# First-block value projection on raw gained input with late token scaling, and K-outer weight slots for the value and memory projections

A Trainium2 kernel in Tile, reviewed for correctness before it was run.

## The reference

~~~python
import jax, jax.numpy as jnp
from jax import lax
import numpy as np
D_MODEL = 1024
BATCH = 1
SEQ = 2048
DEPTH = 2
N_MEM = 256
HEAD_DIM = 64
EPS = 1e-6
A_HEADS = 8
A_WIDTH = A_HEADS * HEAD_DIM
CHUNK = 128
POOL_WINDOWS = (2, 4, 8, 16)
B_GROUPS = len(POOL_WINDOWS)
B_GROUP_DIM = 128
B_WIDTH = B_GROUPS * B_GROUP_DIM
C_Q_HEADS = 8
C_KV_HEADS = 2
C_GROUP = C_Q_HEADS // C_KV_HEADS
C_Q_WIDTH = C_Q_HEADS * HEAD_DIM
C_KV_WIDTH = C_KV_HEADS * HEAD_DIM
WINDOW = 128
BLOCK = 128
D_WIDTH = 512
CONV_WIDTH = 31
M_HEADS = 4
M_WIDTH = M_HEADS * HEAD_DIM
OUT_WIDTH = A_WIDTH + B_WIDTH + M_WIDTH
EVEN_SIZES = (A_WIDTH, A_WIDTH, A_WIDTH, B_WIDTH, B_WIDTH, M_WIDTH, M_WIDTH)
ODD_SIZES = (C_Q_WIDTH, C_KV_WIDTH, C_KV_WIDTH, C_Q_WIDTH, D_WIDTH, D_WIDTH, D_WIDTH, M_WIDTH, M_WIDTH)
EVEN_IN = sum(EVEN_SIZES)
ODD_IN = sum(ODD_SIZES)
N_EVEN = (DEPTH + 1) // 2
N_ODD = DEPTH // 2
kernel_name = "hybrid_gmlp_pool_swa_conv_memory_trunk"
def _split(z, sizes):
    idx = list(np.cumsum(sizes)[:-1])
    return jnp.split(z, idx, axis=-1)
def rms_norm(x, g):
    xf = x.astype(jnp.float32)
    y = xf * lax.rsqrt(jnp.mean(xf * xf, axis=-1, keepdims=True) + EPS)
    return (y * g.astype(jnp.float32)).astype(x.dtype)
def layer_norm(x, g, b):
    xf = x.astype(jnp.float32)
    mu = jnp.mean(xf, axis=-1, keepdims=True)
    xc = xf - mu
    y = xc * lax.rsqrt(jnp.mean(xc * xc, axis=-1, keepdims=True) + EPS)
    return (y * g.astype(jnp.float32) + b.astype(jnp.float32)).astype(x.dtype)
def chunked_sgu(u, v, ln_g, ln_b, w_s, b_s):
    bn, s, _ = u.shape
    nc = s // CHUNK
    vn = layer_norm(v, ln_g, ln_b).reshape(bn, nc, CHUNK, A_HEADS, HEAD_DIM)
    mask = jnp.tril(jnp.ones((CHUNK, CHUNK), dtype=bool))[None]
    w = jnp.where(mask, w_s, jnp.zeros_like(w_s)).astype(vn.dtype)
    sg = jnp.einsum('hts,bnshd->bnthd', w, vn) + b_s.T.astype(vn.dtype)[None, None, :, :, None]
    return u * sg.reshape(bn, s, A_WIDTH)
def multiscale_pool(xb, w_g, scale):
    bn, s, _ = xb.shape
    xg = xb.reshape(bn, s, B_GROUPS, B_GROUP_DIM)
    xf = xg.astype(jnp.float32)
    c = jnp.cumsum(xf, axis=1)
    t = jnp.arange(s)
    outs = []
    for g, w in enumerate(POOL_WINDOWS):
        cg = c[:, :, g]
        prev = jnp.pad(cg, ((0, 0), (w, 0), (0, 0)))[:, :s]
        cnt = jnp.minimum(t + 1, w).astype(jnp.float32)[None, :, None]
        outs.append((cg - prev) / cnt)
    pooled = jnp.stack(outs, axis=2)
    diff = (pooled - xf).astype(xb.dtype)
    y = jnp.einsum('bsgc,gcd->bsgd', diff, w_g)
    return y.reshape(bn, s, B_WIDTH) * scale
def swa_sink_attention(q, k, v, qn, kn, sink):
    bn, s, _ = q.shape
    nb = s // BLOCK
    q = rms_norm(q.reshape(bn, s, C_Q_HEADS, HEAD_DIM), qn)
    k = rms_norm(k.reshape(bn, s, C_KV_HEADS, HEAD_DIM), kn)
    v = v.reshape(bn, s, C_KV_HEADS, HEAD_DIM)
    qb = q.reshape(bn, nb, BLOCK, C_KV_HEADS, C_GROUP, HEAD_DIM)
    def band(z):
        zb = z.reshape(bn, nb, BLOCK, C_KV_HEADS, HEAD_DIM)
        prev = jnp.pad(zb, ((0, 0), (1, 0), (0, 0), (0, 0), (0, 0)))[:, :nb]
        return jnp.concatenate([prev, zb], axis=2)
    kb, vb = band(k), band(v)
    sc = jnp.einsum('bnqkgd,bnskd->bnkgqs', qb, kb).astype(jnp.float32) * (HEAD_DIM ** -0.5)
    qi = jnp.arange(BLOCK)[:, None]
    kj = jnp.arange(2 * BLOCK)[None, :]
    rel = qi + BLOCK - kj
    key_abs = jnp.arange(nb)[:, None] * BLOCK + jnp.arange(2 * BLOCK)[None, :] - BLOCK
    valid = ((rel >= 0) & (rel < WINDOW))[None] & (key_abs >= 0)[:, None, :]
    sc = jnp.where(valid[None, :, None, None], sc, jnp.finfo(jnp.float32).min)
    sk = sink.astype(jnp.float32).reshape(C_KV_HEADS, C_GROUP)[None, None, :, :, None]
    m = jnp.maximum(jnp.max(sc, axis=-1), sk)
    p = jnp.exp(sc - m[..., None])
    denom = jnp.sum(p, axis=-1) + jnp.exp(sk - m)
    p = (p / denom[..., None]).astype(vb.dtype)
    o = jnp.einsum('bnkgqs,bnskd->bnqkgd', p, vb)
    return o.reshape(bn, s, C_Q_WIDTH)
def conformer_conv(a, b, dw, dw_b, ln_g, ln_b, pw):
    h = a * jax.nn.sigmoid(b)
    h = lax.conv_general_dilated(h, dw[:, None, :].astype(h.dtype), window_strides=(1,),
                                 padding=[(CONV_WIDTH - 1, 0)],
                                 dimension_numbers=('NWC', 'WIO', 'NWC'),
                                 feature_group_count=D_WIDTH) + dw_b
    h = jax.nn.silu(layer_norm(h, ln_g, ln_b))
    return h @ pw
def memory_attention(q, mem_n, w_kv, qn, kn):
    bn, s, _ = q.shape
    q = rms_norm(q.reshape(bn, s, M_HEADS, HEAD_DIM), qn)
    k, v = jnp.split(mem_n @ w_kv, 2, axis=-1)
    k = rms_norm(k.reshape(bn, N_MEM, M_HEADS, HEAD_DIM), kn)
    v = v.reshape(bn, N_MEM, M_HEADS, HEAD_DIM)
    sc = jnp.einsum('bshd,bmhd->bhsm', q, k).astype(jnp.float32) * (HEAD_DIM ** -0.5)
    p = jax.nn.softmax(sc, axis=-1).astype(v.dtype)
    o = jnp.einsum('bhsm,bmhd->bshd', p, v)
    return o.reshape(bn, s, M_WIDTH)
def setup_inputs(seed: int = 0) -> dict:
    key = jax.random.key(seed)
    ks = jax.random.split(key, 32)
    nrm = lambda k, shape, s: jax.random.normal(k, shape, jnp.float32) * s
    gain = lambda k, shape: 1.0 + 0.02 * jax.random.normal(k, shape, jnp.float32)
    return {
        "x": nrm(ks[0], (BATCH, SEQ, D_MODEL), 1.0),
        "mem": nrm(ks[1], (BATCH, N_MEM, D_MODEL), 1.0),
        "norm_g": gain(ks[2], (DEPTH, D_MODEL)),
        "mem_norm_g": gain(ks[3], (D_MODEL,)),
        "w_mem_kv": nrm(ks[4], (DEPTH, D_MODEL, 2 * M_WIDTH), D_MODEL ** -0.5),
        "m_qnorm": gain(ks[5], (DEPTH, HEAD_DIM)),
        "m_knorm": gain(ks[6], (DEPTH, HEAD_DIM)),
        "w_in_even": nrm(ks[7], (N_EVEN, D_MODEL, EVEN_IN), D_MODEL ** -0.5),
        "w_out_even": nrm(ks[8], (N_EVEN, OUT_WIDTH, D_MODEL), 0.5 * OUT_WIDTH ** -0.5),
        "a_ln_g": gain(ks[9], (N_EVEN, A_WIDTH)),
        "a_ln_b": nrm(ks[10], (N_EVEN, A_WIDTH), 0.02),
        "a_ws": nrm(ks[11], (N_EVEN, A_HEADS, CHUNK, CHUNK), CHUNK ** -0.5),
        "a_bs": gain(ks[12], (N_EVEN, A_HEADS, CHUNK)),
        "b_w": nrm(ks[13], (N_EVEN, B_GROUPS, B_GROUP_DIM, B_GROUP_DIM), B_GROUP_DIM ** -0.5),
        "b_scale": gain(ks[14], (N_EVEN, B_WIDTH)),
        "w_in_odd": nrm(ks[15], (N_ODD, D_MODEL, ODD_IN), D_MODEL ** -0.5),
        "w_out_odd": nrm(ks[16], (N_ODD, OUT_WIDTH, D_MODEL), 0.5 * OUT_WIDTH ** -0.5),
        "c_qnorm": gain(ks[17], (N_ODD, HEAD_DIM)),
        "c_knorm": gain(ks[18], (N_ODD, HEAD_DIM)),
        "c_sink": nrm(ks[19], (N_ODD, C_Q_HEADS), 1.0),
        "d_dw": nrm(ks[20], (N_ODD, CONV_WIDTH, D_WIDTH), CONV_WIDTH ** -0.5),
        "d_dw_b": nrm(ks[21], (N_ODD, D_WIDTH), 0.02),
        "d_ln_g": gain(ks[22], (N_ODD, D_WIDTH)),
        "d_ln_b": nrm(ks[23], (N_ODD, D_WIDTH), 0.02),
        "d_pw": nrm(ks[24], (N_ODD, D_WIDTH, D_WIDTH), D_WIDTH ** -0.5),
    }
def reference(x, mem, norm_g, mem_norm_g, w_mem_kv, m_qnorm, m_knorm,
              w_in_even, w_out_even, a_ln_g, a_ln_b, a_ws, a_bs, b_w, b_scale,
              w_in_odd, w_out_odd, c_qnorm, c_knorm, c_sink,
              d_dw, d_dw_b, d_ln_g, d_ln_b, d_pw):
    mem_n = rms_norm(mem, mem_norm_g)
    h = x
    for layer in range(DEPTH):
        i = layer // 2
        xn = rms_norm(h, norm_g[layer])
        if layer % 2 == 0:
            z = xn @ w_in_even[i]
            u, v, ga, xb, gb, qm, gm = _split(z, EVEN_SIZES)
            ya = chunked_sgu(u, v, a_ln_g[i], a_ln_b[i], a_ws[i], a_bs[i]) * jax.nn.silu(ga)
            yb = multiscale_pool(xb, b_w[i], b_scale[i]) * jax.nn.silu(gb)
            ym = memory_attention(qm, mem_n, w_mem_kv[layer], m_qnorm[layer], m_knorm[layer]) * jax.nn.silu(gm)
            y = jnp.concatenate([ya, yb, ym], axis=-1) @ w_out_even[i]
        else:
            z = xn @ w_in_odd[i]
            qc, kc, vc, gc, da, db, gd, qm, gm = _split(z, ODD_SIZES)
            yc = swa_sink_attention(qc, kc, vc, c_qnorm[i], c_knorm[i], c_sink[i]) * jax.nn.silu(gc)
            yd = conformer_conv(da, db, d_dw[i], d_dw_b[i], d_ln_g[i], d_ln_b[i], d_pw[i]) * jax.nn.silu(gd)
            ym = memory_attention(qm, mem_n, w_mem_kv[layer], m_qnorm[layer], m_knorm[layer]) * jax.nn.silu(gm)
            y = jnp.concatenate([yc, yd, ym], axis=-1) @ w_out_odd[i]
        h = h + y
    return h
_first_inputs = setup_inputs
def setup_inputs(seed=0):
    import zlib
    import numpy as np
    out = dict(_first_inputs(seed))
    spreads = {}
    factors = {'mem': 3.146,
     'norm_g': 6.094,
     'mem_norm_g': 8.0,
     'w_mem_kv': 3.006,
     'm_qnorm': 8.0,
     'm_knorm': 8.0,
     'a_ln_g': 25.854,
     'a_ln_b': 25.456,
     'a_bs': 8.0,
     'b_scale': 8.0,
     'c_qnorm': 44.499,
     'c_knorm': 45.921,
     'c_sink': 64.0,
     'd_dw_b': 64.0,
     'd_ln_g': 64.0,
     'd_ln_b': 64.0}
    for name, (base, spread) in spreads.items():
        noise = np.random.default_rng([zlib.crc32(name.encode()), seed]).standard_normal(out[name].shape)
        drawn = base * np.exp(spread * noise) if base else spread * noise
        out[name] = __import__('jax').numpy.asarray(drawn.astype(out[name].dtype))
    for name, factor in factors.items():
        out[name] = (out[name] * factor).astype(out[name].dtype)
    return out
_narrow_inputs = setup_inputs
def setup_inputs(seed=0):
    out = dict(_narrow_inputs(seed))
    wider = {'a_bs': 5.02,
     'b_scale': 5.68,
     'c_qnorm': 7.68,
     'c_knorm': 7.49,
     'd_ln_g': 9.29,
     'd_ln_b': 9.87}
    for name, times in wider.items():
        mean = out[name].mean()
        out[name] = (mean + times * (out[name] - mean)).astype(out[name].dtype)
    return out
_drawn_inputs = setup_inputs
def setup_inputs(seed=0):
    import zlib
    import numpy as np
    out = dict(_drawn_inputs(seed))
    spreads = {}
    factors = {}
    for name, (base, spread) in spreads.items():
        noise = np.random.default_rng([zlib.crc32(name.encode()), seed]).standard_normal(out[name].shape)
        drawn = base * np.exp(spread * noise) if base else spread * noise
        out[name] = __import__('jax').numpy.asarray(drawn.astype(out[name].dtype))
    for name, factor in factors.items():
        out[name] = (out[name] * factor).astype(out[name].dtype)
    return out
~~~

## The kernel before

This version passed the check below.

Parts that the change does not touch are left out, as marked.

~~~python
from contextlib import ExitStack, contextmanager
import numpy as np
import concourse.bass as bass
import concourse.tile as tile
from concourse import mybir
from concourse.masks import make_identity
from concourse._compat import with_exitstack
F32 = mybir.dt.float32
F32R = mybir.dt.float32r
AF = mybir.ActivationFunctionType
ALU = mybir.AluOpType
AX = mybir.AxisListType
ET = mybir.EngineType
PSUM = bass.MemoryType.PSUM
P = 128
S = 2048
D = 1024
TB = 512
NB = S // TB
NT = TB // P
KC = D // P
EPS = 1e-6
NEG = -1e30
AHEAD = 400
TAPS = 31
HALO = TAPS - 1
WINDOWS = (2, 4, 8, 16)
_KEPT = (("ng0", 8), ("ng1", 8), ("alng", 4), ("dwb", 4), ("dlg", 4), ("dlb", 4), ("sink", 8),
         ("upp", P), ("turned", P), ("invc", 64), ("bones", 2))
_ONCE = (("mg", 8), ("alnb", 4), ("bsc", 4), ("dw", 4 * TAPS), ("mq0", 64), ("mk0", 64), ("mq1", 64), ("mk1", 64),
         ("cq", 64), ("ck", 64))
_COLS = {}
# ... lines 33 to 38 left out
_NKEPT = _layout(0, _KEPT)
_NONCE = _layout(1, _ONCE)
@with_exitstack
def trunk(ctx: ExitStack, tc: tile.TileContext, x, mem, par, par1, wkv, w_v, w_cm0, w_kvc, w_cm1, w_o0, w_o1, awt, bw, dpw, abse, out):
    nc = tc.nc
    V, A, G, T = nc.vector, nc.scalar, nc.gpsimd, nc.tensor
    big = ctx.enter_context(tc.tile_pool(name="big", bufs=1))
    mov = ctx.enter_context(tc.tile_pool(name="mov", bufs=1))
    wp = ctx.enter_context(tc.tile_pool(name="wp", bufs=3))
    pp_ = ctx.enter_context(tc.tile_pool(name="pp", bufs=1))
    const = ctx.enter_context(tc.tile_pool(name="const", bufs=1))
    rp = ctx.enter_context(tc.tile_pool(name="rp", bufs=2))
    sb = ctx.enter_context(tc.tile_pool(name="sb", bufs=1))
    sm = ctx.enter_context(tc.tile_pool(name="sm", bufs=2))
    ps = ctx.enter_context(tc.tile_pool(name="ps", bufs=1, space=PSUM))
    def bank(tag, bufs):
        return ps.tile([P, TB], F32, tag=tag, name=tag, bufs=bufs)
    spare = [0, False]
    def mm_bank():
        spare[0] += 1
        return bank("cv", 1) if spare[1] and spare[0] % 3 == 0 else bank("mm", 2)
    def tr_bank():
        return bank("tr", 4)
    def sc_bank():
# ... lines 63 to 65 left out
    def short(dt=F32):
        return pp_.tile([P, TB + 14], dt, tag="u2", name="u2", bufs=4)
    def half(tag, bufs, dt=F32):
        pool = mov if tag in ("yh", "yl", "q") else sb
        return pool.tile([P, TB], dt, tag=tag, name=tag, bufs=bufs)
    def small(tag, n):
        return sm.tile([P, n], F32, tag=f"s{n}", name=tag, bufs={1: 6, 2: 6, 4: 8, 6: 2, 8: 10, 16: 4, 32: 2}[n])
    pc = const.tile([P, _NKEPT], F32, name="pc")
    once = sb.tile([P, D], F32, tag="row", name="once", bufs=4)
    def par_of(name):
        t, a, b = _COLS[name]
        return (pc, once)[t][:, a:b]
    ident = const.tile([P, P], F32, name="ident")
    make_identity(nc, ident)
    nhalf = const.tile([P, 8], F32, name="nhalf")
    V.memset(nhalf, -0.5)
    ones = const.tile([P, P], F32, name="ones")
    V.memset(ones, 1.0)
    xtail = const.tile([P, 4, HALO], F32, name="xtail")
    V.memset(xtail, 0.0)
    @contextmanager
    def behind(*engines):
        with ExitStack() as st:
            for e in engines:
                traced = reversed(nc.cur_bb.bb.instructions)
                st.enter_context(tc.issue_after(next(i for i in traced if i.engine == e)))
            yield
    def hi_of(hi, raw):
        return A.copy(hi, raw)
    def lo_of(eng, lo, raw, hi):
        eng.tensor_tensor(lo, raw, hi.bitcast(F32), op=ALU.subtract)
    def mm3(out, lh, ll, rh, rl, first, last):
        T.matmul(out, lhsT=lh, rhs=rh, start=first, stop=False)
        T.matmul(out, lhsT=lh, rhs=rl, start=False, stop=False)
        T.matmul(out, lhsT=ll, rhs=rh, start=False, stop=last)
    def together(first, *made):
        for m in made:
            tc.add_manual_dep(first.ins, m.ins.name, mybir.DependencyInfo(
# ... lines 104 to 106 left out
    def wslot(src, n=1024, eng=None, key=None):
        w = wp.tile([P, 2, 1024], F32R, tag="w", name="w", bufs=4)[:, :, :n]
        hi, lo = w[:, 0], w[:, 1]
        if key in halves:
            nc.sync.dma_start(w.bitcast(F32), halves[key])
            return hi, lo
        raw = rp.tile([P, 1024], F32, tag="wr", name="wr", bufs=2)[:, :n]
        nc.sync.dma_start(raw, src)
        hi_of(hi, raw)
        turns[0] += 1
        lo_of(eng or (V if turns[0] % share[0] == 0 else G), lo, raw, hi)
        if key:
            halves[key] = tc.dram_tile([P, 2, n], F32, name="w_" + "_".join(map(str, key)))
            nc.sync.dma_start(halves[key], w.bitcast(F32))
        return hi, lo
    def view(pair, pat, **kw):
        return [t.rearrange(pat, **kw) for t in pair]
    def rsq(tag, src, n, mul):
        t = small(tag + "a", n)
        if mul is None:
            V.tensor_scalar(t, src, EPS, None, op0=ALU.add)
        else:
            V.tensor_scalar(t, src, mul, EPS, op0=ALU.mult, op1=ALU.add)
        r = small(tag + "b", n)
        G.tensor_tensor(r, t, nhalf[:, :n], op=ALU.pow)
        return r
    def square_sum(srcs, n_buf=1):
        bufs = []
        for _ in range((n_buf + 2) // 2):
            t = p_tile().rearrange("p a b -> p (a b)")
            bufs += [t[:, :TB], t[:, TB:]]
        total, bufs = bufs[0], bufs[1:]
        for i, src in enumerate(srcs):
            sq = bufs[i % n_buf] if i else total
            A.activation(sq, src, AF.Square)
            if i:
                (V if n_buf > 1 else G).tensor_tensor(total, total, sq, op=ALU.add)
        return total, bufs[0]
    def token_scale(sums, width):
        total, free = sums
        n = width // P
        pb = tr_bank()
        for t in range(n):
            for c in range(0, TB, width):
                T.matmul(pb[:, 2 * t:2 * t + 2], lhsT=total[:, c + t * P:c + (t + 1) * P], rhs=ones[:, :2],
                         start=(c == 0), stop=(c + width == TB))
        r = rsq("nrs", pb[:, 0:2 * n:2], n, 1.0 / D)
        diag = free[:, :width]
        V.tensor_tensor(diag.rearrange("p (t c) -> p t c", c=P), ident.unsqueeze(1).to_broadcast([P, n, P]),
                        r.unsqueeze(2).to_broadcast([P, n, P]), op=ALU.mult)
        return diag
    def spread(diag, width):
        pb = tr_bank()[:, :width]
        T.matmul(pb, lhsT=ones, rhs=diag, start=True, stop=True)
        return pb
    def scaled(src, gain, r):
        V.scalar_tensor_tensor(src, src, gain, r, op0=ALU.mult, op1=ALU.mult)
    def xn_tile():
        return [big.tile([P, KC, TB], F32R, tag=t, name=t, bufs=1) for t in ("xnh", "xnl")]
    sgu_d = tc.dram_tile([P, 12 * P], F32, name="sgu_d")
    def sgu_tile():
        t = sb.tile([P, 15 * P], F32, tag="kt", name="sgu", bufs=1)[:, :12 * P]
        w3 = t.rearrange("p (h t) -> p h t", t=P)
        return t, w3[:, :8], w3[:, 8:]
    bsc = const.tile([P, 4], F32, name="bsc")
    dwh = const.tile([P, 4, TAPS], F32, name="dwh")
    nsink = const.tile([P, 8], F32, name="nsink")
    gk = const.tile([P, 64], F32, name="gk")
    htail = const.tile([P, 4, HALO], F32, name="htail")
    ktail = const.tile([P, 4, P], F32R, name="ktail")
    vtail = const.tile([P, P], F32, name="vtail")
    mkv = [tc.dram_tile([2, P, TB], F32, name=f"mkv{l}") for l in range(2)]
    def prep_even():
# ... lines 180 to 183 left out
        for h in range(8):
            G.affine_select(out=wt[:, h, :], in_=wt[:, h, :], pattern=[[1, P]], base=0,
                            channel_multiplier=-1, compare_op=ALU.is_ge, fill=0.0)
        pb = tr_bank()
        for h in range(8):
            T.matmul(pb[64 * (h % 2):64 * (h % 2) + 64, (h // 2) * P:(h // 2 + 1) * P],
                     lhsT=ones[:, :64], rhs=wt[:, h, :], start=True, stop=True)
        for i in range(4):
            V.scalar_tensor_tensor(
                abias[:, i, :], pb[:, i * P:(i + 1) * P], par_of("alnb")[:, i:i + 1],
                abias[:, i, :], op0=ALU.mult, op1=ALU.add)
        V.tensor_scalar(bsc, par_of("bsc"), 0.5, None, op0=ALU.mult)
        nc.sync.dma_start(sgu_d, t)
        return wt, abias
    def prep_odd():
        V.tensor_scalar(dwh.rearrange("p a b -> p (a b)"), par_of("dw"), 0.5, None, op0=ALU.mult)
        V.tensor_scalar(nsink, par_of("sink"), -1.0, None, op0=ALU.mult)
        V.tensor_tensor(gk, par_of("cq"), par_of("ck"), op=ALU.mult)
        V.memset(htail, 0.0)
        V.tensor_copy(ktail, htail.rearrange("p a b -> p (a b)")[:, :1].unsqueeze(2).to_broadcast([P, 4, P]))
        V.memset(vtail, 0.0)
    def mem_start():
        hx = sb.tile([P, 4, HALO + TB], F32, tag="hx", name="hx", bufs=1).rearrange("p a b -> p (a b)")
        nc.sync.dma_start(hx[:, :2 * D], mem)
        return hx, square_sum([hx[:, c * TB:(c + 1) * TB] for c in range(4)])
    def mem_norm(hx, diag):
        memt = [[pp_.tile([P, 4, 256], F32R, tag="p", name="p", bufs=4) for _ in range(2)] for _ in range(2)]
        m3 = hx[:, :2 * D].rearrange("p (k m) -> p k m", k=KC)
        r = spread(diag, 256)
        for k in range(KC):
            scaled(m3[:, k, :], par_of("mg")[:, k:k + 1], r)
        for j in range(2):
            src = m3[:, 4 * j:4 * j + 4, :]
            hi_of(memt[0][j], src)
            lo_of(V, memt[1][j], src, memt[0][j])
        return memt
    def prep_mem(memt):
        for l in range(2):
            gm = sb.tile([P, P], F32, tag="kn", name="kn", bufs=2)[:, :64]
            V.tensor_tensor(gm, par_of(f"mq{l}"), par_of(f"mk{l}"), op=ALU.mult)
            kv = sb.tile([P, 2, 2, 256], F32, tag="pt", name="kv", bufs=2)
            for hf in range(2):
                ws = [view(wslot(wkv[l, hf, q]), "p (k n) -> p k n", k=4) for q in range(2)]
                for mt in range(2):
                    pb = mm_bank()[:, :256]
                    ms = slice(mt * P, (mt + 1) * P)
                    for k in range(KC):
                        wh, wl = ws[k // 4]
                        mm3(pb, memt[0][k // 4][:, k % 4, ms], memt[1][k // 4][:, k % 4, ms],
                            wh[:, k % 4, :], wl[:, k % 4, :], k == 0, k == KC - 1)
                    if hf:
                        A.copy(kv[:, 1, mt, :], pb)
                    else:
                        mem_keys(gm, mt, pb, kv[:, 0])
            nc.sync.dma_start(mkv[l].rearrange("a p m -> p a m"), kv.rearrange("p a b m -> p a (b m)"))
    def mem_keys(gm, mt, pb, dst):
        sq = short()
        A.activation(sq[:, :256], pb, AF.Square)
        ss = small("mss", 4)
        V.tensor_reduce(ss, sq[:, :256].rearrange("p (h d) -> p h d", h=4), axis=AX.X, op=ALU.add)
        r = rsq("mrs", ss, 4, 1.0 / 64)
        kn = short()
        kv3 = kn[:, :256].rearrange("p (h d) -> p h d", h=4)
        V.tensor_tensor(kv3, pb.rearrange("p (h d) -> p h d", h=4),
                        r.unsqueeze(2).to_broadcast([P, 4, 64]), op=ALU.mult)
        V.tensor_tensor(kv3, kv3, gm.unsqueeze(1).to_broadcast([P, 4, 64]), op=ALU.mult)
        tb = tr_bank()
        for c in range(2):
            T.transpose(tb[:, c * P:(c + 1) * P], kn[:, c * P:(c + 1) * P], ident)
        A.copy(dst.rearrange("p c (t m) -> p c t m", t=2)[:, :, mt, :], tb[:, :256].rearrange("p (c m) -> p c m", c=2))
    lowr, high = slice(0, 64), slice(64, 128)
    def stack_keys(dst, src):
        for g, rows in enumerate((lowr, high)):
            for to in (lowr, high):
                A.copy(dst[to, g], src[rows])
            for to in (lowr, high):
                lo_of(V, dst[to, 2 + g], src[rows], dst[rows, g])
    def stack_queries(pb):
        qq = [half("q", 8, F32R) for _ in range(2)]
        for g, (rows, other) in enumerate(((lowr, high), (high, lowr))):
            A.copy(qq[g][rows], pb[rows])
            lo_of(V, qq[g][other], pb[rows], qq[g][rows])
        return qq
    def score(out, q, g, cols, keys):
        T.matmul(out, lhsT=q[g][:, cols], rhs=keys[:, g], start=True, stop=False)
        T.matmul(out, lhsT=q[g][:, cols], rhs=keys[:, 2 + g], start=False, stop=True)
    bg = []
    def pump(n):
        for _ in range(n):
            if bg:
                bg.pop(0)()
    def proj(xn, w_cm, unit):
        wh, wl = view(wslot(w_cm[unit], key=("cm", int(w_cm is w_cm1), unit)), "p (k c) -> p k c", k=KC)
        pb = mm_bank()
        for k in range(KC):
            mm3(pb, wh[:, k, :], wl[:, k, :], xn[0][:, k, :], xn[1][:, k, :], k == 0, k == KC - 1)
        pump(2)
        return pb
    def finish(y):
        hi = half("yh", 4, F32R)
        lo = half("yl", 4, F32R)
        done[0] = hi_of(hi, y)
        lo_of(G, lo, y, hi)
        return hi, lo
    def gate(st, w_cm, unit):
        pb = proj(st["xn"], w_cm, unit)
# ... lines 290 to 317 left out
    def p_tile():
        return pp_.tile([P, 4, 256], F32, tag="p", name="p", bufs=4)
# ... lines 320 to 322 left out
    def turn(p):
        pt = sb.tile([P, 2, 4, P], F32, tag="pt", name="pt", bufs=2)
# ... lines 325 to 332 left out
    def mem_scores(km, qs, qr, tt):
# ... lines 334 to 336 left out
        for n in range(2):
            for hh in range(2):
                score(banks[hh][:, n * 256:(n + 1) * 256], qs[n], hh, slice(tt * P, (tt + 1) * P), km[:, :, n, :])
        for hh in range(2):
            V.tensor_reduce(mx[:, 2 * hh:2 * hh + 2], banks[hh].rearrange("p (n m) -> p n m", n=2), axis=AX.X, op=ALU.max)
# ... lines 342 to 344 left out
        for h in range(4):
            A.activation(p[:, h, :], banks[h // 2][:, (h % 2) * 256:(h % 2) * 256 + 256], AF.Exp,
                         bias=nb[:, h:h + 1], scale=qr[:, tt, h:h + 1], accum_out=den[:, h:h + 1])
        rd = small("mrd", 4)
        V.reciprocal(rd, den)
        weigh(p, rd)
        return p
    def mem_values(ys, vm, p, tt):
        pt, made = turn(p)
        pv = pv_bank()
        with tc.high_priority(offset=AHEAD):
            for n in range(2):
                for i, mt in enumerate((1, 0)):
                    for g in range(2):
                        mm = T.matmul(
                                 pv[64 * g:64 * g + 64, n * P:(n + 1) * P],
                                 lhsT=vm[:, mt, (2 * n + g) * 64:(2 * n + g + 1) * 64], rhs=pt[:, mt, 2 * g + n, :],
                                 start=(i == 0), stop=(i == 1), skip_group_check=True)
                        if n + i + g == 0:
# ... lines 364 to 367 left out
    def load_mem(l):
        km = sb.tile([P, 4, 2, 256], F32R, tag="km", name="km", bufs=1)
        vm = sb.tile([P, 2, 256], F32, tag="vm", name="vm", bufs=1)
        t = short()[:, :TB]
        nc.sync.dma_start(t, mkv[l][0])
        nc.sync.dma_start(vm.rearrange("p a b -> p (a b)"), mkv[l][1])
        stack_keys(km, t.rearrange("p (c m) -> p c m", c=2))
        return km, vm
    def memory(l, q, ys, fill):
        qs, qr = q
        km, vm = load_mem(l)
        ps_ = [None] * NT
        for tt in range(NT + 1):
            if tt < NT:
                ps_[tt] = mem_scores(km, qs, qr, tt)
            if tt > 0:
                mem_values(ys, vm, ps_[tt - 1], tt - 1)
            if tt < NT:
                fill(tt)
        return [finish(y) for y in ys]
    paced, rate, done = [], [1], [None]
    class Norm:
        def __init__(self, src, gains, in_odd, n_buf=1):
            self.gains, self.xs = gains, []
            parts = [sb.tile([P, D], F32, tag="pt", name="x", bufs=2) for _ in range(2)]
            if in_odd:
                hx = sb.tile([P, 4, HALO + TB], F32, tag="hx", name="hx", bufs=1).rearrange("p a b -> p (a b)")
                parts += [hx[:, :D], hx[:, D:2 * D]]
            else:
                parts += [p_tile().rearrange("p a b -> p (a b)") for _ in range(2)]
            for j, r in enumerate(parts):
                nc.sync.dma_start(r, src[j])
                self.xs += [r[:, :TB], r[:, TB:]]
            self.total = square_sum(self.xs, n_buf)
        def measure(self):
            self.diag = token_scale(self.total, TB)
        def scale(self):
            r = spread(self.diag, TB)
            paced.extend(lambda k=k: scaled(self.xs[k], self.gains[:, k:k + 1], r) for k in range(KC))
        def scale_split(self):
            xn = xn_tile()
            r = spread(self.diag, TB)
            for k in range(KC):
                t = short()[:, :TB]
                V.scalar_tensor_tensor(t, self.xs[k], self.gains[:, k:k + 1], r, op0=ALU.mult, op1=ALU.mult)
                hi_of(xn[0][:, k, :], t)
                lo_of((G, V)[k % 2], xn[1][:, k, :], t, xn[0][:, k, :])
            return xn
        def split(self):
            flush()
            xn = xn_tile()
            def one(k):
                hi_of(xn[0][:, k, :], self.xs[k])
                lo_of(G, xn[1][:, k, :], self.xs[k], xn[0][:, k, :])
            rate[0] = 3
            paced.extend(lambda k=k: one(k) for k in range(KC))
            return xn
    def pace(after):
        with tc.issue_after(after.ins), tc.issue_after(done[0].ins):
            for f in paced[:rate[0]]:
                f()
# ... lines 429 to 433 left out
    def out_steps(st, first, ys):
        rows = st["rows"]
        w_o = w_o1 if st["odd"] else w_o0
        n = len(ys)
        per = KC // n
        ws = {}
        def step(u):
            q, c = divmod(u, per)
            if q not in ws:
                ws[q] = view(wslot(w_o[first + q], key=("o", int(st["odd"]), first + q)), "p (u k n) -> p u k n", u=per, k=n)
            wh, wl = ws[q]
            pb = mm_bank()
            for k in range(n):
                mm3(pb, wh[:, c, k, :], wl[:, c, k, :], ys[k][0], ys[k][1], k == 0, k == n - 1)
            pump(2)
            row = rows[u // 2][:, (u % 2) * TB:(u % 2 + 1) * TB]
            add = V.tensor_tensor(row, pb, row, op=ALU.add)
            pace(add)
        return [lambda u=u: step(u) for u in range(KC)]
    def project_out(st, first, ys):
        for f in out_steps(st, first, ys):
            f()
    def start_rows(st, src):
        st["rows"] = [sb.tile([P, D], F32, tag="row", name="row", bufs=4) for _ in range(4)]
# ... lines 458 to 466 left out
    def pool_windows(st, df_, g):
# ... lines 468 to 475 left out
        while step < w:
            m = n - step
            nxt = short()
            G.tensor_tensor(nxt[:, :m], cur[:, step:step + m], cur[:, :m], op=ALU.add)
            cur, n, step = nxt, m, 2 * step
        V.tensor_copy(xtail[:, g, :], hx[:, g, TB:])
        df = hx[:, g, HALO:]
        n = 16 if b == 0 else 0
        if n:
            t16 = small("t16", n)
            V.tensor_tensor(t16, cur[:, :n], par_of("invc")[:, g * n:(g + 1) * n], op=ALU.mult)
            V.tensor_tensor(df[:, :n], t16, df[:, :n], op=ALU.subtract)
        V.scalar_tensor_tensor(df[:, n:], cur[:, n:TB], 1.0 / w, df[:, n:], op0=ALU.mult, op1=ALU.subtract)
        df_[g] = df
    def pool_map(st, g, df, wb):
        y = gate(st, w_cm0, 12 + g)
        hi = short(F32R)[:, :TB]
        lo = short(F32R)[:, :TB]
        hi_of(hi, df)
        lo_of(V, lo, df, hi)
        pv = tr_bank()
        mm3(pv, wb[0][:, g, :], wb[1][:, g, :], hi, lo, True, True)
        V.scalar_tensor_tensor(y, pv, bsc[:, g:g + 1], y, op0=ALU.mult, op1=ALU.mult)
        return finish(y)
    def sgu(st, i, xhs, wt, abias):
        y = gate(st, w_cm0, 4 + i)
        pv = pv_bank()
        with tc.high_priority(offset=AHEAD):
            for tt in range(NT):
                for hh in range(2):
                    T.matmul(pv[64 * hh:64 * hh + 64, tt * P:(tt + 1) * P],
                             lhsT=xhs[tt][:, (2 * i + hh) * 64:(2 * i + hh + 1) * 64],
                             rhs=wt[:, 2 * i + hh, :], start=True, stop=True)
        t1 = short()[:, :TB]
        V.scalar_tensor_tensor(
            t1.rearrange("p (c t) -> p c t", c=NT), pv.rearrange("p (c t) -> p c t", c=NT),
            par_of("alng")[:, i:i + 1], abias[:, i, :].unsqueeze(1).to_broadcast([P, NT, P]),
            op0=ALU.mult, op1=ALU.add)
        V.tensor_tensor(y, t1, y, op=ALU.mult)
        pb = proj(st["xn"], w_cm0, i)
        last = V.scalar_tensor_tensor(y, pb, 0.5, y, op0=ALU.mult, op1=ALU.mult)
        y = finish(y)
        pace(last)
        return y
    def even(st, ahead):
        b, xn = st["b"], st["xn"]
        if b:
            t, wt, abias = sgu_tile()
            nc.sync.dma_start(t, sgu_d)
        xhs = [half("xc", 4) for _ in range(NT)]
        for hf in range(2):
            if b == 0 and hf == 0:
                ws = first_v
            else:
                with behind(ET.DVE):
                    ws = [view(wslot(w_v[hf, j], key=("v", hf, j)), "p (k n) -> p k n", k=4) for j in range(2)]
            for tt in range(NT):
                pb = mm_bank()[:, :256]
                ts = slice(tt * P, (tt + 1) * P)
                for k in range(KC):
                    wh, wl = ws[k // 4]
                    mm3(pb, xn[0][:, k, ts], xn[1][:, k, ts], wh[:, k % 4, :], wl[:, k % 4, :], k == 0, k == KC - 1)
                A.copy(xhs[tt][:, hf * 256:(hf + 1) * 256], pb)
                if hf:
                    standard(xhs[tt], xhs[tt])
        if b == 0:
            with behind(ET.PE, ET.SP, ET.Pool, ET.DVE, ET.Activation):
                wt, abias = prep_even()
                prep_odd()
            mx, total = mem_start()
            diag = token_scale(total, 256)
        q = queries(st, w_cm0, (16, 17), 4, "qm")
        if b == 0:
            memt = mem_norm(mx, diag)
        gm = [gate(st, w_cm0, 18 + n) for n in range(2)]
        if b == 0:
            prep_mem(memt)
        start_rows(st, x[b])
        hx = st["hx"] = sb.tile([P, 4, HALO + TB], F32, tag="hx", name="hx", bufs=1)
        V.tensor_copy(hx[:, :, :HALO], xtail)
        df = [None] * 4
        ym = memory(0, q, gm, lambda tt: pool_windows(st, df, tt))
        nx = ahead()
        wb = view(wslot(bw, TB, key=("bw",)), "p (g d) -> p g d", g=4)
        yb = [pool_map(st, g, df[g], wb) for g in range(3)]
        project_out(st, 8, ym)
        yb.append(pool_map(st, 3, df[3], wb))
        ya = [sgu(st, 0, xhs, wt, abias)]
        steps = out_steps(st, 4, yb)
        for f in steps[:4]:
            f()
        with behind(ET.PE):
            nx.measure()
        for f in steps[4:]:
            f()
        nx.scale()
        rate[0] = 4
        for n in range(1, 4):
            ya.append(sgu(st, n, xhs, wt, abias))
        st["next"] = nx.split()
        project_out(st, 0, ya)
        flush()
        store_rows(st, h1[b])
    def standard(pb, xh):
        bs = small("bst", 6)
        V.bn_stats(bs, pb)
        ag = small("bag", 2)
        V.bn_aggr(ag, bs)
        r = rsq("ars", ag[:, 1:2], 1, None)
        V.tensor_scalar(xh, pb, ag[:, 0:1], r, op0=ALU.subtract, op1=ALU.mult)
        return xh
    def glu_gate(st, u):
        pb = proj(st["xn"], w_cm1, 12 + u)
        th = st["th"] = short()
        A.activation(th[:, :TB], pb, AF.Tanh, scale=0.5)
    def glu(st, u):
        hx, th = st["hx"], st["th"]
        pa = proj(st["xn"], w_cm1, 8 + u)
        V.scalar_tensor_tensor(hx[:, u, HALO:], th[:, :TB], 1.0, pa, op0=ALU.add, op1=ALU.mult)
        V.tensor_copy(htail[:, u, :], hx[:, u, TB:])
        cv = half("xc", 4)
        st["conv"].append(cv)
        acc = bank("cv", 1)
        def tap(k):
# ... lines 600 to 607 left out
    def keys(st):
        xn, kt, va = st["xn"], st["kt"], st["va"]
        ws = [view(wslot(w_kvc[q], key=("kvc", q)), "p (k n) -> p k n", k=4) for q in range(2)]
        for tt in range(NT):
# ... lines 612 to 624 left out
            kn = sb.tile([P, P], F32, tag="kn", name="kn", bufs=2)
# ... lines 626 to 633 left out
    def odd(st, ahead):
        b, xn = st["b"], st["xn"]
        start_rows(st, h1[b])
        hx = sb.tile([P, 4, HALO + TB], F32, tag="hx", name="hx", bufs=1)
        V.tensor_copy(hx[:, :, :HALO], htail)
        kt = sb.tile([P, 4, P + TB], F32R, tag="kt", name="kt", bufs=1)
        va = sb.tile([P, NT + 1, P], F32, tag="va", name="va", bufs=1)
# ... lines 641 to 750 left out
    def swa_values(st, ys, pp, tt):
        pts, made = [], []
        for g in range(2):
# ... lines 754 to 756 left out
            pt = sb.tile([P, 2, 4, P], F32, tag="pt", name="pt", bufs=2)
# ... lines 758 to 765 left out
        with tc.high_priority(offset=AHEAD):
            for m in range(2):
                for g in (1, 0):
                    mm = T.matmul(
                             pv[64 * g:64 * g + 64, :], lhsT=st["va"][:, tt + m, 64 * g:64 * g + 64],
                             rhs=pts[g][:, m].rearrange("p h t -> p (h t)"), start=(m == 0), stop=(m == 1),
                             skip_group_check=True)
                    if m == 0 and g == 1:
                        together(mm, *made)
        for n in range(4):
            yv = ys[n][:, tt * P:(tt + 1) * P]
            V.scalar_tensor_tensor(yv, pv[:, n * P:(n + 1) * P], 0.5, yv, op0=ALU.mult, op1=ALU.mult)
    def conv_norm(st):
        pump(len(bg))
        cv = st["conv"]
        xhs = []
        for tt in range(NT):
            if tt % 2 == 0:
                pair = p_tile().rearrange("p h m -> p (h m)")
            tb = tr_bank()
            for u in range(4):
                T.transpose(tb[:, u * P:(u + 1) * P], cv[u][:, tt * P:(tt + 1) * P], ident)
            xhs.append(standard(tb, pair[:, (tt % 2) * TB:(tt % 2 + 1) * TB]))
        return xhs
    def conv_swish(st, xhs):
        cv = st["conv"]
        hd = []
        for u in range(4):
            tb = tr_bank()
            for tt in range(NT):
                T.transpose(tb[:, tt * P:(tt + 1) * P], xhs[tt][:, u * P:(u + 1) * P], ident)
            yy = short()
            A.activation(yy[:, :TB], tb, AF.Identity, scale=par_of("dlg")[:, u:u + 1], bias=par_of("dlb")[:, u:u + 1])
            th = short()
            A.activation(th[:, :TB], yy[:, :TB], AF.Tanh, scale=0.5)
            h = cv[u]
            V.scalar_tensor_tensor(h, th[:, :TB], 1.0, yy[:, :TB], op0=ALU.add, op1=ALU.mult)
            if u % 2 == 0:
                pair = [pp_.tile([P, 4, 256], F32R, tag="p", name="p", bufs=4).rearrange("p h m -> p (h m)")
                        for _ in range(2)] if u == 0 else pair
            hi = half("q", 8, F32R)
            lo = pair[u // 2][:, (u % 2) * TB:(u % 2 + 1) * TB]
            hi_of(hi, h)
            lo_of(V, lo, h, hi)
            hd.append((hi, lo))
        return hd
    def conv_mix(st, hd, ys):
        ws = [view(wslot(dpw[q], key=("dpw", q)), "p (k n) -> p k n", k=2) for q in range(2)]
        for u in range(4):
            pb = mm_bank()
            for k in range(4):
                us = slice(u * P, (u + 1) * P)
                wh, wl = ws[k // 2]
                mm3(pb, wh[:, k % 2, us], wl[:, k % 2, us], hd[k][0], hd[k][1], k == 0, k == 3)
            pace(V.scalar_tensor_tensor(ys[u], pb, 0.25, ys[u], op0=ALU.mult, op1=ALU.mult))
        return [finish(y) for y in ys]
    h1 = [tc.dram_tile([4, P, D], F32, name=f"h1_{b}") for b in range(NB)]
    order = [(0, 0), (0, 1), (1, 0), (0, 2), (1, 1), (0, 3), (1, 2), (1, 3)][:_STAGES]
    lead = Norm(x[0], par_of("ng0"), False, 3)
    nc.sync.dma_start(pc, par)
    first_v = [wslot(w_v[0, 0], eng=G, key=("v", 0, 0))]
    lead.measure()
    with behind(ET.DVE):
        first_v.append(wslot(w_v[0, 1], eng=V, key=("v", 0, 1)))
    first_v = [view(w, "p (k n) -> p k n", k=4) for w in first_v]
    xn = lead.scale_split()
    for n, (is_odd, b) in enumerate(order):
        def ahead():
            if n + 1 < len(order):
                o2, b2 = order[n + 1]
                return Norm(h1[b2] if o2 else x[b2], par_of("ng1" if o2 else "ng0"), is_odd)
        st = dict(odd=is_odd, b=b, xn=xn, last=n + 1 == len(order))
        share[0] = _SHARE[is_odd]
        spare[1] = not is_odd
        (odd if is_odd else even)(st, ahead)
        xn = st.get("next")
_STAGES = 8
_OUT = (NB, 4, P, D)
_SHARE = (3, 1000)
_SEQ = ("f6 q S0 g2 S1 g2 V0 f1 S2 V1 f1 S3 V2 f2 s0 V3 f2 e "
        "s1 o2 v0 s2 v1 o2 s3 v2 o2 v3")
_TC = dict(schedule_with_timeline_sim=True)
_INS = ["x", "mem", "par", "par1", "wkv", "w_v", "w_cm0", "w_kvc", "w_cm1", "w_o0", "w_o1", "awt", "bw", "dpw", "abse"]
def _cm_units(w, cols):
    u = w.reshape(KC, P, w.shape[1])[:, :, cols]
    u = u.reshape(KC, P, len(cols) // P, P)
    return np.ascontiguousarray(u.transpose(2, 1, 0, 3)).reshape(len(cols) // P, P, KC * P)
def _tm_slots(w, per):
    k, n = w.shape
    v = w.reshape(k // P // per, per, P, n).transpose(0, 2, 1, 3)
    return np.ascontiguousarray(v).reshape(k // P // per, P, per * n)
def _out_slots(w, n):
    per = KC // n
    v = w.reshape(n, P, n, per, P).transpose(2, 1, 3, 0, 4)
    return np.ascontiguousarray(v).reshape(n, P, D)
def _chan(v):
    return v.reshape(-1, P).T
def _rep(v):
    return np.broadcast_to(v.reshape(1, -1), (P, v.size))
def _lay_out(i):
    a = {}
    f = np.float32
    a["x"] = i["x"][0].reshape(NB, TB, 4, 2, P).transpose(0, 2, 4, 3, 1).reshape(NB, 4, P, D)
    a["mem"] = i["mem"][0].reshape(256, KC, P).transpose(2, 1, 0).reshape(P, 2 * D)
    w0, w1 = i["w_in_even"][0], i["w_in_odd"][0]
    a["w_cm0"] = _cm_units(w0, np.r_[0:512, 1024:3072])
    a["w_v"] = np.stack([_tm_slots(w0[:, 512 + 256 * h:768 + 256 * h], 4) for h in range(2)])
    hp = np.concatenate([np.arange(64) + 64 * h for h in (0, 4, 1, 5, 2, 6, 3, 7)])
    a["w_cm1"] = _cm_units(w1, np.r_[hp, 768 + hp, 1280:3328])
    a["w_kvc"] = _tm_slots(w1[:, 512:768], 4)
    a["wkv"] = np.stack([[_tm_slots(w[:, 256 * h:256 * h + 256], 4) for h in range(2)] for w in i["w_mem_kv"]])
    rows1 = np.r_[hp, 512:1280]
    for n, w in (("w_o0", i["w_out_even"][0]), ("w_o1", i["w_out_odd"][0][rows1])):
        a[n] = np.concatenate([_out_slots(w[P * k:P * (k + m)], m) for k, m in ((0, 4), (4, 4), (8, 2))])
    a["awt"] = i["a_ws"][0].transpose(2, 0, 1)
    a["bw"] = i["b_w"][0].transpose(1, 0, 2).reshape(P, 4 * P)
    a["dpw"] = _tm_slots(i["d_pw"][0], 2)
    par = np.zeros((P, _NKEPT), f)
    par1 = np.zeros((P, _NONCE), f)
    def put(name, v):
        t, s, e = _COLS[name]
        (par, par1)[t][:, s:e] = v
    put("ng0", _chan(i["norm_g"][0]))
    put("ng1", _chan(i["norm_g"][1]))
    put("mg", _chan(i["mem_norm_g"]))
    for n, s in (("alng", "a_ln_g"), ("alnb", "a_ln_b"), ("bsc", "b_scale"), ("dwb", "d_dw_b"),
                 ("dlg", "d_ln_g"), ("dlb", "d_ln_b")):
        put(n, _chan(i[s][0]))
    put("dw", i["d_dw"][0].reshape(TAPS, 4, P).transpose(2, 1, 0).reshape(P, 4 * TAPS))
# ... lines 895 to 899 left out
    put("ck", _rep(i["c_knorm"][0]))
    ab = np.broadcast_to(i["a_bs"][0].reshape(4, 2, 1, P), (4, 2, 64, P))
    a["abse"] = ab.transpose(1, 2, 0, 3).reshape(P, 4, P)
    q = np.arange(P)[:, None]
    kj = np.arange(P)[None, :]
    put("upp", (kj > q).astype(f))
    put("turned", (kj >= q).astype(f))
    inv = np.array([[1.0 / min(t + 1, w) for t in range(16)] for w in WINDOWS], f)
    put("invc", _rep(inv))
    put("bones", (np.arange(P)[:, None] // 64 == np.arange(2)[None, :]).astype(f))
    a["par"], a["par1"] = par, par1
    return {k: np.ascontiguousarray(v) for k, v in a.items()}
def kernel(**inputs):
    import concourse.bacc as _bacc
    from concourse.bass_utils import run_bass_kernel_spmd as _run
    laid = _lay_out({k: np.asarray(v) for k, v in inputs.items()})
    nc = _bacc.Bacc("TRN2", target_bir_lowering=False, num_devices=1, dynamic_dma_scratch_size=1024)
    arrays, args = {}, []
    for name in _INS:
        a = laid[name]
        arrays[f"in_{name}_dram"] = a
        args.append(nc.dram_tensor(f"in_{name}_dram", a.shape, mybir.dt.from_np(a.dtype), kind="ExternalInput").ap())
    o = nc.dram_tensor("out_0_dram", _OUT, F32, kind="ExternalOutput").ap()
    with tile.TileContext(nc, **_TC) as tc:
        trunk(tc, *args, o)
    r = _run(nc, [arrays], core_ids=[0])
# ... lines 926 to 928 left out
~~~

## The change

The first even block no longer waits for its RMS norm before the tensor engine starts. `split_raw` splits `x * gain` into high and low halves, the value projection runs on those, and the per-token norm factor is applied as the `scale` of the PSUM evacuation. The value and memory-KV weights are re-laid in K order, two K-chunks by 512 columns per slot, so each slot is consumed as it arrives and several PSUM banks accumulate side by side. The normalised `xn` for the remaining projections is built afterwards by `scale_split`.

~~~diff
--- before.py
+++ after.py
@@ -153,9 +153,9 @@
         r = rsq("nrs", pb[:, 0:2 * n:2], n, 1.0 / D)
         diag = free[:, :width]
         V.tensor_tensor(diag.rearrange("p (t c) -> p t c", c=P), ident.unsqueeze(1).to_broadcast([P, n, P]),
                         r.unsqueeze(2).to_broadcast([P, n, P]), op=ALU.mult)
-        return diag
+        return diag, r
     def spread(diag, width):
         pb = tr_bank()[:, :width]
         T.matmul(pb, lhsT=ones, rhs=diag, start=True, stop=True)
         return pb
@@ -221,21 +221,19 @@
         for l in range(2):
             gm = sb.tile([P, P], F32, tag="kn", name="kn", bufs=2)[:, :64]
             V.tensor_tensor(gm, par_of(f"mq{l}"), par_of(f"mk{l}"), op=ALU.mult)
             kv = sb.tile([P, 2, 2, 256], F32, tag="pt", name="kv", bufs=2)
-            for hf in range(2):
-                ws = [view(wslot(wkv[l, hf, q]), "p (k n) -> p k n", k=4) for q in range(2)]
-                for mt in range(2):
-                    pb = mm_bank()[:, :256]
-                    ms = slice(mt * P, (mt + 1) * P)
-                    for k in range(KC):
-                        wh, wl = ws[k // 4]
-                        mm3(pb, memt[0][k // 4][:, k % 4, ms], memt[1][k // 4][:, k % 4, ms],
-                            wh[:, k % 4, :], wl[:, k % 4, :], k == 0, k == KC - 1)
-                    if hf:
-                        A.copy(kv[:, 1, mt, :], pb)
-                    else:
-                        mem_keys(gm, mt, pb, kv[:, 0])
+            pbs = [mm_bank() for _ in range(2)]
+            for j in range(4):
+                wh, wl = view(wslot(wkv[l, j]), "p (k n) -> p k n", k=2)
+                for k in (2 * j, 2 * j + 1):
+                    for mt in range(2):
+                        ms = slice(mt * P, (mt + 1) * P)
+                        mm3(pbs[mt], memt[0][k // 4][:, k % 4, ms], memt[1][k // 4][:, k % 4, ms],
+                            wh[:, k % 2, :], wl[:, k % 2, :], k == 0, k == KC - 1)
+            for mt in range(2):
+                A.copy(kv[:, 1, mt, :], pbs[mt][:, 256:])
+                mem_keys(gm, mt, pbs[mt][:, :256], kv[:, 0])
             nc.sync.dma_start(mkv[l].rearrange("a p m -> p a m"), kv.rearrange("p a b m -> p a (b m)"))
     def mem_keys(gm, mt, pb, dst):
         sq = short()
         A.activation(sq[:, :256], pb, AF.Square)
@@ -386,9 +384,9 @@
                 fill(tt)
         return [finish(y) for y in ys]
     paced, rate, done = [], [1], [None]
     class Norm:
-        def __init__(self, src, gains, in_odd, n_buf=1):
+        def __init__(self, src, gains, in_odd, n_buf=1, between=None):
             self.gains, self.xs = gains, []
             parts = [sb.tile([P, D], F32, tag="pt", name="x", bufs=2) for _ in range(2)]
             if in_odd:
                 hx = sb.tile([P, 4, HALO + TB], F32, tag="hx", name="hx", bufs=1).rearrange("p a b -> p (a b)")
@@ -397,11 +395,29 @@
                 parts += [p_tile().rearrange("p a b -> p (a b)") for _ in range(2)]
             for j, r in enumerate(parts):
                 nc.sync.dma_start(r, src[j])
                 self.xs += [r[:, :TB], r[:, TB:]]
-            self.total = square_sum(self.xs, n_buf)
+                if between:
+                    between(j)
+            if not between:
+                self.total = square_sum(self.xs, n_buf)
+        def split_raw(self):
+            hi = [half(t, 4, F32R) for t in ("yh", "yl") for _ in range(4)]
+            lo = [half("q", 8, F32R) for _ in range(KC)]
+            bufs = [p_tile().rearrange("p a b -> p (a b)") for _ in range(2)]
+            bufs = [b[:, c:c + TB] for b in bufs for c in (0, TB)]
+            for k in range(KC):
+                g = self.gains[:, k:k + 1]
+                A.activation(hi[k], self.xs[k], AF.Identity, scale=g)
+                V.scalar_tensor_tensor(lo[k], self.xs[k], g, hi[k].bitcast(F32), op0=ALU.mult, op1=ALU.subtract)
+                sq = bufs[1 + k % 3] if k else bufs[0]
+                A.activation(sq, self.xs[k], AF.Square)
+                if k:
+                    V.tensor_tensor(bufs[0], bufs[0], sq, op=ALU.add)
+            self.total = bufs[0], bufs[1]
+            return hi, lo
         def measure(self):
-            self.diag = token_scale(self.total, TB)
+            self.diag, self.r = token_scale(self.total, TB)
         def scale(self):
             r = spread(self.diag, TB)
             paced.extend(lambda k=k: scaled(self.xs[k], self.gains[:, k:k + 1], r) for k in range(KC))
         def scale_split(self):
@@ -522,29 +538,37 @@
         if b:
             t, wt, abias = sgu_tile()
             nc.sync.dma_start(t, sgu_d)
         xhs = [half("xc", 4) for _ in range(NT)]
-        for hf in range(2):
-            if b == 0 and hf == 0:
-                ws = first_v
+        src = [[t[:, k, :] for k in range(KC)] for t in xn] if xn else lead_raw
+        pbs = [tr_bank() for _ in range(NT)]
+        for j in range(4):
+            if b:
+                with behind(ET.DVE):
+                    w = wslot(w_v[j], key=("v", j))
             else:
-                with behind(ET.DVE):
-                    ws = [view(wslot(w_v[hf, j], key=("v", hf, j)), "p (k n) -> p k n", k=4) for j in range(2)]
-            for tt in range(NT):
-                pb = mm_bank()[:, :256]
-                ts = slice(tt * P, (tt + 1) * P)
-                for k in range(KC):
-                    wh, wl = ws[k // 4]
-                    mm3(pb, xn[0][:, k, ts], xn[1][:, k, ts], wh[:, k % 4, :], wl[:, k % 4, :], k == 0, k == KC - 1)
-                A.copy(xhs[tt][:, hf * 256:(hf + 1) * 256], pb)
-                if hf:
-                    standard(xhs[tt], xhs[tt])
+                w = first_v[j]
+            wh, wl = view(w, "p (k n) -> p k n", k=2)
+            for k in (2 * j, 2 * j + 1):
+                for tt in range(NT):
+                    ts = slice(tt * P, (tt + 1) * P)
+                    mm3(pbs[tt], src[0][k][:, ts], src[1][k][:, ts], wh[:, k % 2, :], wl[:, k % 2, :], k == 0, k == KC - 1)
+        if not xn:
+            lead.measure()
+        for tt in range(NT):
+            if xn:
+                A.copy(xhs[tt], pbs[tt])
+            else:
+                A.activation(xhs[tt], pbs[tt], AF.Identity, scale=lead.r[:, tt:tt + 1])
+            standard(xhs[tt], xhs[tt])
+        if not xn:
+            xn = st["xn"] = lead.scale_split()
         if b == 0:
             with behind(ET.PE, ET.SP, ET.Pool, ET.DVE, ET.Activation):
                 wt, abias = prep_even()
                 prep_odd()
             mx, total = mem_start()
-            diag = token_scale(total, 256)
+            diag, _ = token_scale(total, 256)
         q = queries(st, w_cm0, (16, 17), 4, "qm")
         if b == 0:
             memt = mem_norm(mx, diag)
         gm = [gate(st, w_cm0, 18 + n) for n in range(2)]
@@ -820,16 +844,14 @@
             pace(V.scalar_tensor_tensor(ys[u], pb, 0.25, ys[u], op0=ALU.mult, op1=ALU.mult))
         return [finish(y) for y in ys]
     h1 = [tc.dram_tile([4, P, D], F32, name=f"h1_{b}") for b in range(NB)]
     order = [(0, 0), (0, 1), (1, 0), (0, 2), (1, 1), (0, 3), (1, 2), (1, 3)][:_STAGES]
-    lead = Norm(x[0], par_of("ng0"), False, 3)
     nc.sync.dma_start(pc, par)
-    first_v = [wslot(w_v[0, 0], eng=G, key=("v", 0, 0))]
-    lead.measure()
-    with behind(ET.DVE):
-        first_v.append(wslot(w_v[0, 1], eng=V, key=("v", 0, 1)))
-    first_v = [view(w, "p (k n) -> p k n", k=4) for w in first_v]
-    xn = lead.scale_split()
+    first_v = []
+    lead = Norm(x[0], par_of("ng0"), False,
+                between=lambda j: first_v.append(wslot(w_v[j], eng=G, key=("v", j))))
+    lead_raw = lead.split_raw()
+    xn = None
     for n, (is_odd, b) in enumerate(order):
         def ahead():
             if n + 1 < len(order):
                 o2, b2 = order[n + 1]
@@ -868,13 +890,13 @@
     a["x"] = i["x"][0].reshape(NB, TB, 4, 2, P).transpose(0, 2, 4, 3, 1).reshape(NB, 4, P, D)
     a["mem"] = i["mem"][0].reshape(256, KC, P).transpose(2, 1, 0).reshape(P, 2 * D)
     w0, w1 = i["w_in_even"][0], i["w_in_odd"][0]
     a["w_cm0"] = _cm_units(w0, np.r_[0:512, 1024:3072])
-    a["w_v"] = np.stack([_tm_slots(w0[:, 512 + 256 * h:768 + 256 * h], 4) for h in range(2)])
+    a["w_v"] = _tm_slots(w0[:, 512:1024], 2)
     hp = np.concatenate([np.arange(64) + 64 * h for h in (0, 4, 1, 5, 2, 6, 3, 7)])
     a["w_cm1"] = _cm_units(w1, np.r_[hp, 768 + hp, 1280:3328])
     a["w_kvc"] = _tm_slots(w1[:, 512:768], 4)
-    a["wkv"] = np.stack([[_tm_slots(w[:, 256 * h:256 * h + 256], 4) for h in range(2)] for w in i["w_mem_kv"]])
+    a["wkv"] = np.stack([_tm_slots(w, 2) for w in i["w_mem_kv"]])
     rows1 = np.r_[hp, 512:1280]
     for n, w in (("w_o0", i["w_out_even"][0]), ("w_o1", i["w_out_odd"][0][rows1])):
         a[n] = np.concatenate([_out_slots(w[P * k:P * (k + m)], m) for k, m in ((0, 4), (4, 4), (8, 2))])
     a["awt"] = i["a_ws"][0].transpose(2, 0, 1)
~~~

## The check

The check is the build for the chip, then a run in the instruction-level simulator with its race detector on. The run must end, and the outputs must be finite and agree with the reference within bounds. The ways it can end:

A. it passes
B. a data race: two accesses to the same memory (SBUF, PSUM or DRAM) that nothing orders, a PSUM bank conflict among them
C. a semaphore race: a wait that different increments can meet, or an increment or clear that is not ordered with a wait and can change what the wait sees
D. deadlock or hang: instructions wait on each other for ever, whether the build finds the cycle, the simulator stops, or the run times out
E. NaN or inf turns up in an output or on the way
F. wrong values: finite, but they differ from the reference by more than the check allows
G. a read of memory that was never written or still holds another tile's data, or an access out of bounds
H. the build refuses the kernel: no space, an operand or instruction that the hardware rules do not allow, or a check of the builder such as low-precision accumulation
I. the chip stops the program with an error

## The review, before the run

**PSUM tag `tr`, first block (least trusted).** `tr_bank` is `bank("tr", 4)`, so the tag has four slots. `even` now takes `pbs = [tr_bank() for _ in range(NT)]` with NT = 512 // 128 = 4. The K loop writes all four, beginning at j = 0, k = 0, tt = 0..3. No `tr` tile is written earlier in the program, because the old early `lead.measure()` is gone. These four banks therefore fill the tag.

After the loop, with `xn` None, comes `lead.measure()`. It calls `token_scale`, whose `pb = tr_bank()` is the fifth tile of the tag. Its first write is `T.matmul(pb[:, 2 * t:2 * t + 2], lhsT=total...)`, which needs one of the four banks released.

- A bank of `pbs` is released only after its last reader.
- The only reader is `A.activation(xhs[tt], pbs[tt], AF.Identity, scale=lead.r[:, tt:tt + 1])`.
- `lead.r` is the `r` returned by `token_scale`. `rsq("nrs", pb[:, 0:2 * n:2], ...)` computes it from that fifth bank.

The cycle is: fifth bank → release of some `pbs[tt]` → its evacuation → `lead.r` → fifth bank. All four `pbs` tiles have the same kind of reader, so none can go first.

Reordering does not rescue it. Tiles of one tag get their slots in the order in which the code first writes them, so the measuring matmul cannot overtake the `pbs` writes. A free `mm`, `cv` or other bank does not help, because the tag is fixed. Tile adds correct waits, but it cannot satisfy a circular one, and the build's scheduler should report it.

Calling `lead.measure()` before the `pbs` writes would avoid this: its bank is freed once `rsq` has read it. Drawing its bank from `mm` would also avoid it.

**Same path for b > 0.** `A.copy(xhs[tt], pbs[tt])` needs no later `tr` tile, so there is no cycle there.

**SBUF slots in the lead.** Tag `p` (4) holds two tiles of x and two of squares, exactly four. Tag `pt` (2) holds two of x. `yh` 4, `yl` 4 and `q` 8 take the 16 raw halves exactly. Tag `w` (4) holds `first_v[0..3]`, and `wr` (2) drains as each slot is split. No further tile of these tags is needed before the K loop ends. `scale_split` uses `u2` and `xnh`/`xnl`.

**Square sum.** `bufs[0]` is the total and `bufs[1 + k % 3]` rotates over the other three. `bufs[1]` becomes the diagonal later, and Tile orders that write after its last read.

**Accumulation groups.** Each `pbs` tile is a whole 2 KiB bank with 512 fp32 columns, one group per bank. `start` is set only at k = 0 and `stop` only at k = 7. Interleaving across banks does not clear another group's written-bits, which the Trainium skill's "PSUM — Partial Sum Buffer" page limits to one bank.

**Memory KV.** Two `mm_bank()` tiles are open at once, from `mm` (2) plus `cv` (1), and they are evacuated without needing another. Columns 0–255 go to `mem_keys` and 256–511 to values, matching `jnp.split`. The `tr` tile inside `mem_keys` depends on no held `tr` bank.

**Layouts.** `_tm_slots(w, 2)` gives [4, P, 2·512], matching `"p (k n) -> p k n", k=2` and `w_v[j]`, `wkv[l, j]`. Contraction chunk 2j + i is slot j, row i.

**Numerics.** The norm factor is per token. Tokens are output partitions here, so scaling after the matmul is exact algebra. LayerNorm still sees the scaled v, so its EPS keeps its meaning. `lo = x*g - hi` recovers the residual as before.

**Callers of `token_scale`.** Both unpack the pair: `self.diag, self.r` and `diag, _`.

**Races and semaphores.** Tile derives all of them; no manual semaphore is added.

Chances: A 5, B 1, C 1, D 86, E 1, F 1, G 1, H 3, I 1.

Forecast: D

## The result

The version deadlocked.

~~~text
DeadlockException: Deadlock detected!
Tile hx_847 (needed by I-848, InstTensorCopy from kernel.py::579) is waiting for a slot of tag 'hx' (without tag= or offset=, a tile's tag is its name) of pool 'sb' (bufs=1); all of that tag's slots are held by hx_420.
Tile tr_301 (needed by I-302, InstMatmult from kernel.py::151) is waiting for a slot of tag 'tr' (without tag= or offset=, a tile's tag is its name) of pool 'ps' (bufs=4); all of that tag's slots are held by tr_201, tr_202, tr_203, tr_204.
Tile row_842 (needed by I-846, InstDMACopy from kernel.py::475) is waiting for a slot of tag 'row' (without tag= or offset=, a tile's tag is its name) of pool 'sb' (bufs=4); all of that tag's slots are held by once_83, row_839, row_840, row_841.
Tile wr_667 (needed by I-668, InstDMACopy from kernel.py::114) is waiting for a slot of tag 'wr' (without tag= or offset=, a tile's tag is its name) of pool 'rp' (bufs=2); all of that tag's slots are held by wr_633, wr_650.
Tile w_632 (needed by I-635, InstTensorCopy from kernel.py::94) is waiting for a slot of tag 'w' (without tag= or offset=, a tile's tag is its name) of pool 'wp' (bufs=4); all of that tag's slots are held by w_441, w_489, w_555, w_591.
If the tiles on a line above must be live at the same time, raise bufs= for their tag or give some of them another tag.
  line 945, in kernel: with tile.TileContext(nc, **_TC) as tc:
~~~

## The repair

A later version passed the same check. Against the failing version:

~~~diff
--- before.py
+++ after.py
@@ -534,19 +534,19 @@
         pace(last)
         return y
     def even(st, ahead):
         b, xn = st["b"], st["xn"]
         if b:
             t, wt, abias = sgu_tile()
             nc.sync.dma_start(t, sgu_d)
         xhs = [half("xc", 4) for _ in range(NT)]
         src = [[t[:, k, :] for k in range(KC)] for t in xn] if xn else lead_raw
-        pbs = [tr_bank() for _ in range(NT)]
+        pbs = [bank(*t) for t in (("mm", 2), ("mm", 2), ("tr", 4), ("tr", 4))] if b == 0 else [tr_bank() for _ in range(NT)]
         for j in range(4):
             if b:
                 with behind(ET.DVE):
                     w = wslot(w_v[j], key=("v", j))
             else:
                 w = first_v[j]
             wh, wl = view(w, "p (k n) -> p k n", k=2)
             for k in (2 * j, 2 * j + 1):
                 for tt in range(NT):
~~~

## Why

**Code order.** In the first block `xn` is None.

1. `pbs = [tr_bank() for _ in range(NT)]` is filled by the K loop. NT is 4, and `tr_bank` is `bank("tr", 4)`, so these four banks are the whole tag.
2. After the loop `lead.measure()` calls `token_scale`, which takes another `tr_bank()` and writes it with the matmul on `total`.
3. Only then come the readers of the four: `A.activation(xhs[tt], pbs[tt], AF.Identity, scale=lead.r[:, tt:tt + 1])`.

The holders stand before the waiter, but their release stands after it and depends on it. `lead.r` comes from `rsq("nrs", pb[:, 0:2 * n:2], ...)`, which reads the fifth bank. So the measuring matmul waits for a `pbs` bank, each `pbs` bank waits for its evacuation, the evacuation waits for `lead.r`, and `lead.r` waits for the measuring matmul.

**The message.** The second line is this cycle: `tr_301`, needed by a matmul at `kernel.py::151`, waits while `tr_201` to `tr_204` hold all four slots. The numbers agree. The K loop issues 4 slots × 2 chunks × 4 token tiles × 3 matmuls = 96 instructions. These are exactly numbers 205 to 300, so 301 is the next tile created, the bank of `token_scale`.

**The other four lines follow from it.** Their waiting tiles have higher numbers and come later in the code.

- `wr_633`, `wr_650` and `wr_667` stand 17 apart. One slot of the new `prep_mem` loop makes two tiles, three instructions in `wslot` and 2 × 2 × 3 = 12 matmuls, also 17. They are successive memory-weight slots.
- `wr_633` cannot drain because its `w_632` has no slot. The holders `w_441` to `w_591` were made between that first `tr` wait and `prep_mem`, where `queries` and `gate` project. Those projections need the `xn` of `scale_split`, which needs `lead.diag`, which needs `lead.r`.
- `hx_420` fits the tile of `mem_start`. `mem_norm` still has to read it, after a `spread` that takes a `tr` bank behind `tr_301`.
- `once_83` still has readers in `mem_norm`.

Raising `bufs` for those tags would therefore leave the first cycle in place.

**The repair.** One line changes. For `b == 0` the four banks become `(("mm", 2), ("mm", 2), ("tr", 4), ("tr", 4))`. Two `tr` slots stay free, so `token_scale` writes without waiting for a held bank, `rsq` reads it, `lead.r` exists, and all four banks can be evacuated. The next users of `mm` are the later projections, which come after the evacuation and are not needed for `lead.r`. The dependency loop is gone, so this is a cure and not a silenced check; the later version passed.

For `b > 0` the `else` branch keeps four `tr` banks. `A.copy(xhs[tt], pbs[tt])` needs no later `tr` tile, so that path never had the cycle. The K-order weight layout, `split_raw` and the memory-KV loop are unchanged by the repair. The K-outer order is why four banks are open at once, and the raw split is why their evacuation needs `lead.r`; neither makes the cycle once `token_scale` has a free bank. The memory-KV loop has no part in it.

**Not settled.** By the slot count, moving a single bank off `tr`, or calling `lead.measure()` before the K loop, should also break the cycle. Neither was run.

## On a chip

The build raised the exception on leaving the `TileContext`, so no program reached the simulator or a chip. The limit is the four slots of the tag, not a PSUM rule of the hardware. By the code, a program with this same bank assignment and these waits would stall TensorE and ScalarE on each other for ever, by way of the VectorE and GpSimd steps of `rsq`, the unsatisfiable set of waits that the Trainium skill's "Debugging Trainium Hangs" page names as a cause of hangs; this was not run.

## The review in hindsight

The forecast and the mechanism were right. The deciding step was to count the tag and then ask what frees it: "These four banks therefore fill the tag", followed by the chain "fifth bank → release of some `pbs[tt]` → its evacuation → `lead.r` → fifth bank". Comparing the two evacuations settled why the same four banks are harmless for later blocks: `A.copy` carries no scale from `token_scale`, while the first-block `A.activation` does.

It also closed the escape through reordering, since slots of one tag go in code order of first writes.

The fixes it proposed, an earlier `lead.measure()` or an `mm` bank for the measurement, differ from the repair that was run, which moved two of the held banks to `mm`. Both proposals remain not run.

## What to carry to other kernels

When a change delays a scale until the evacuation of held PSUM banks, list the tiles needed to compute that scale and check whether any needs a slot of the tag being held. If one does, count the slots at the moment of the late computation: the held tiles plus those that the computation needs live at once must fit `bufs`. In a deadlock report with several lines, look for a line whose holders cannot be released until the waiter itself has run; the others may merely stand behind it, and in that case more buffers for them would cure nothing.
